# A change to a kernel

A Trainium2 kernel in raw Bass. Each change is traced through the code before it is run; then its result is given, and at the end why.

## The inputs

From the reference program:

~~~python
D_MODEL = 1024
BATCH = 1
SEQ = 512
DEPTH = 1
CHUNK = 64
EPS = 1e-6
FFN_DIM = 2816
GLA_HEADS = 4
GLA_DK = D_MODEL // 2
GLA_DV = D_MODEL
GLA_HK = GLA_DK // GLA_HEADS
GLA_HV = GLA_DV // GLA_HEADS
GLA_GK_RANK = 16
GLA_GATE_NORM = 16.0
SSM_D_INNER = 2 * D_MODEL
SSM_HEADDIM = 64
SSM_HEADS = SSM_D_INNER // SSM_HEADDIM
SSM_GROUPS = 8
SSM_HPG = SSM_HEADS // SSM_GROUPS
SSM_DSTATE = 128
SSM_CONV = 4
SSM_CONV_DIM = SSM_D_INNER + 2 * SSM_GROUPS * SSM_DSTATE
ATT_HEADS = 16
ATT_HD = D_MODEL // ATT_HEADS
ATT_W = ATT_HEADS * ATT_HD
ATT_LEFT_CHUNKS = 8
ATT_MAX_REL = 256
N_BRANCH = 3
IN_SIZES = (GLA_DK, GLA_DK, GLA_DV, GLA_DV, GLA_GK_RANK, SSM_D_INNER, SSM_CONV_DIM, SSM_HEADS, ATT_W, ATT_W, ATT_W, N_BRANCH * D_MODEL)
N_IN = sum(IN_SIZES)
kernel_name = 'hybrid_gla_ssd_chunkattn_macaron'
F32 = jnp.float32
~~~

The reference program's inputs, by name, type and shape:

~~~text
x: float32 [1, 512, 1024]
ffn1_norm: float32 [1, 1024]
ffn1_w_gate: float32 [1, 1024, 2816]
ffn1_w_up: float32 [1, 1024, 2816]
ffn1_w_down: float32 [1, 2816, 1024]
mix_norm: float32 [1, 1024]
w_in: float32 [1, 1024, 15408]
gla_w_gk: float32 [1, 16, 512]
gla_b_gk: float32 [1, 512]
gla_norm: float32 [1, 256]
ssm_conv_w: float32 [1, 4, 4096]
ssm_conv_b: float32 [1, 4096]
ssm_dt_bias: float32 [1, 32]
ssm_A_log: float32 [1, 32]
ssm_D: float32 [1, 32]
ssm_norm: float32 [1, 2048]
attn_rel_bias: float32 [1, 513, 16]
gate_bias: float32 [1, 3072]
w_branch_gla: float32 [1, 1024, 1024]
w_branch_ssm: float32 [1, 2048, 1024]
w_branch_attn: float32 [1, 1024, 1024]
w_out: float32 [1, 1024, 1024]
ffn2_norm: float32 [1, 1024]
ffn2_w_gate: float32 [1, 1024, 2816]
ffn2_w_up: float32 [1, 1024, 2816]
ffn2_w_down: float32 [1, 2816, 1024]
final_norm: float32 [1024]
~~~

## The kernel

This version passes the check below. Parts that the changes do not touch are left out, as marked.

~~~python
from contextlib import ExitStack
import numpy as np
import concourse.bass as bass
from concourse import mybir
F32 = mybir.dt.float32
F32R = mybir.dt.float32r
ALU = mybir.AluOpType
ACT = mybir.ActivationFunctionType
P = 128
T = 512
D = 1024
KT = D // P
# ... lines 13 to 20 left out
HS = NG * HPG
# ... lines 22 to 27 left out
SLAB = 1024
RING = 3
# ... lines 30 to 42 left out
N_SLABS = N_DOWN2 + 3 * KT
DOWN_K = ((0, 8), (8, 15), (15, 22))
W_SSM = 1
W_MERGE1 = W_SSM + 6 * NG
# ... lines 47 to 53 stand in the diff
C_DTB = C_ALOG + HS
NCST = C_DTB + HS
class At:
    def __init__(self, k, i=0, per=0):
        self.k, self.i, self.per = k, i, per
    def __add__(self, d):
        return At(self.k + d, self.i, self.per)
    @property
    def value(self):
        return self.k + self.per * self.i if self.per else self.k
    @property
    def slot(self):
        return self.k % RING
    @property
    def turn(self):
        return self.k // RING + ((self.per // RING) * self.i if self.per else 0)
    @property
    def free(self):
        return self.turn + 1
    @property
    def read(self):
        return self.turn + 2
ROUND = {
# ... lines 77 to 82 left out
    "vector": {
        "conv_const": 1, "group_const": 1, "group_norm": 1, "seg_ready": 1, "xdt_ready": 1, "xte_ready": 1, "cb_masked": 1,
        "m_ready": 1, "conv_done": 4, "ssm_chain": 13, "ssm_y": 4, "ssm_scaled": 2, "ssm_lo": 2,
# ... lines 86 to 98 left out
def after(name, r, j=0):
    return PER[name] * (r + 1) + j + 1
def last(name, r):
    return PER[name] * (r + 1) + PER[name] if not isinstance(r, int) or r >= 0 else PER[name]
def build(nc, a, out):
    ctx = ExitStack()
    with ctx:
# ... lines 106 to 109 left out
        UH = sb("UH", [P, KT, T], F32R, r)
        UL = sb("UL", [P, KT, T], F32R, r)
# ... lines 112 to 117 left out
        RAW = sb("RAW", [P, RING, SLAB])
# ... lines 119 to 133 left out
        WH, WL = (WH01, WH2), (WL01, WL2)
        cst = sb("cst", [P, NCST])
        ident = sb("ident", [P, P])
        ones = sb("ones", [P, P])
        upto_t = sb("upto_t", [P, P])
# ... lines 139 to 146 left out
        SC = sb("SC", [P, 32, HS])
# ... lines 148 to 175 left out
        XT = sb("XT", [P, 2, T], F32, w)
        BT = sb("BT", [P, T], F32, w)
        CT = sb("CT", [P, T], F32, w)
# ... lines 179 to 193 left out
        cum_turned = sb("cum_turned", [P, P], F32, prep)
# ... lines 195 to 248 left out
        I01 = ctx.enter_context(nc.psum_tensor("I01", [P, 2 * T], F32))
        I2 = ctx.enter_context(nc.psum_tensor("I2", [P, T], F32))
        I34 = ctx.enter_context(nc.psum_tensor("I34", [P, 2 * T], F32))
        kept_rows = nc.dram_tensor("kept_rows", (2, TT * HS, CH), F32, kind="Internal").ap()
        sems = {}
        def sem(name):
            sems[name] = ctx.enter_context(nc.semaphore(name))
            return sems[name]
        slab_landed = [sem(f"slab_landed{s}") for s in range(RING)]
        split_hi, split_lo, slab_done = sem("split_hi"), sem("split_lo"), sem("slab_done")
        g_free = [sem(f"g_free{s}") for s in range(3)]
        gate_scaled, gate_ready, gate_rms, hid_ready, hh_ready, hl_ready = (
            sem("gate_scaled"), sem("gate_ready"), sem("gate_rms"), sem("hid_ready"), sem("hh_ready"), sem("hl_ready"))
        h_updated, squared, acc_updated = sem("h_updated"), sem("squared"), sem("acc_updated")
        acc_clear = sem("acc_clear")
        norm_sums, norm_var, norm_rstd, norm_bc = (
            sem("norm_sums"), sem("norm_var"), sem("norm_rstd"), sem("norm_bc"))
        ut_ready, uh_ready, ul_ready = sem("ut_ready"), sem("uh_ready"), sem("ul_ready")
# ... lines 267 to 272 stand in the diff
        m_sum, m_final, mh_ready, ml_ready = sem("m_sum"), sem("m_final"), sem("mh_ready"), sem("ml_ready")
        out_ready, stored, last_done = sem("out_ready"), sem("stored"), sem("last_done")
        dt_act, dt_dve, dt_pe = sem("dt_act"), sem("dt_dve"), sem("dt_pe")
        rows_turned, rows_copied, rows_kept, rows_landed, decay_bounded = (
            sem("rows_turned"), sem("rows_copied"), sem("rows_kept"), sem("rows_landed"), sem("decay_bounded"))
        gk_act, gk_dve, gk_pe, gk_pool = sem("gk_act"), sem("gk_dve"), sem("gk_pe"), sem("gk_pool")
        bias_landed = [sem(f"bias_landed{s}") for s in range(2)]
        bias_masked = sem("bias_masked")
        taps = sem("taps")
        for group in ROUND.values():
            for name in group:
                sem(name)
# ... lines 285 to 292 left out
        def slab(W, n):
            o = SLAB * (n.slot % 2) + (TM_LATER if token_major(n) else 0)
            return W[n.slot // 2][:, o:o + SLAB]
        def update(c):
            bank, k = c % 2, c // 2 % 2
            return (I01, I34)[c // 4][:, bank * T + k * 256:bank * T + (k + 1) * 256]
# ... lines 299 to 305 left out
        def head_psum(e, col, width):
            if col < 2 * T:
                return (I01, I34)[e][:, col:col + width]
            return I2[:, 256 * e + col - 2 * T:256 * e + col - 2 * T + width]
        block = ctx.enter_context(nc.Block())
        @block.sync
        def _(sp):
            slabs = a["slabs"]
            def load(n):
                sp.dma_start(RAW[:, n.slot:n.slot + 1, :],
# ... lines 316 to 322 stand in the diff
            sp.wait_ge(x_landed[KT - 1], 16)
            load(At(2))
            sp.dma_start(cst[:, C_CONV:], a["cst"][:, C_CONV:]).then_inc(cst_rest, 16)
            sp.wait_ge(consts, N_CONSTS)
            for k in range(3):
                sp.dma_start(wgk_raw[32 * k:32 * k + 16, :], a["wgk"]).then_inc(wgk_landed, 16)
            with sp.Fori(1, N_SLABS // RING) as i:
                for j in range(RING):
                    n = At(j, i, RING)
                    sp.wait_ge(split_lo, n.value - (RING - 1))
                    load(n)
            for n in range(N_SLABS // RING * RING, N_SLABS):
                sp.wait_ge(split_lo, n - (RING - 1))
                load(At(n))
            for m in range(0, KT, 2):
                sp.wait_ge(out_ready, m + 2)
                sp.dma_start(out[:, m:m + 2, HALVES[0]], h[:, m:m + 2, HALVES[0]]).then_inc(stored, 16)
        @block.gpsimd
        def _(pool):
# ... lines 342 to 352 left out
            link(nc.gpsimd.memset(ident[:], 0.0))
            link(nc.gpsimd.affine_select(out=ident[:], in_=ident[:], compare_op=ALU.not_equal, fill=1.0, base=0,
                                         pattern=[[-1, P]], channel_multiplier=1))
            link(nc.gpsimd.affine_select(out=upto_t[:], in_=ones[:], compare_op=ALU.is_gt, fill=0.0, base=0,
                                         pattern=[[-1, P]], channel_multiplier=1))
            link(nc.gpsimd.memset(upto_t[CH:P, 0:CH], 0.0))
            link(nc.gpsimd.tensor_copy(after_r[:], upto_t[:]))
            link(nc.gpsimd.affine_select(out=upto_t[:], in_=ones[:], compare_op=ALU.is_ge, fill=0.0, base=0,
                                         pattern=[[1, P]], channel_multiplier=-1))
            link(nc.gpsimd.memset(upto_t[0:CH, CH:P], 0.0))
            link(nc.gpsimd.tensor_copy(causal[0:CH, :], upto_t[0:CH, 0:CH]))
            link(nc.gpsimd.tensor_copy(causal[CH:P, :], upto_t[CH:P, CH:P]))
# ... lines 365 to 394 left out
            nc.gpsimd.tensor_tensor(WGK[32:64, :], wgk_raw[32:64, :], WGK[32:64, :].bitcast(F32),
                                    ALU.subtract).then_inc(wgk_split, 1)
# ... lines 397 to 418 left out
        def _(pe):
            mm = nc.tensor.matmul
            pe.wait_ge(consts, 1)
            for _ in range(WARM):
                mm(I2[:, 0:P], ones[:], ones[:], start=True, stop=True)
            for name, k in ROUND["tensor"].items():
                pe.sem_inc(sems[name], k)
            def need_slab(n):
                pe.wait_ge(split_lo, n.value + 1)
            def blocks(dst, n, k0, k1, RH, RL, begin, end):
                ins = None
                for which, (W, R) in enumerate(((WH, RH), (WH, RL), (WL, RH))):
                    for k in range(k0, k1):
                        ins = mm(dst, slab(W, n)[:, (k - k0) * P:(k - k0 + 1) * P], R[:, k, :],
                                      start=begin and which == 0 and k == k0,
                                      stop=end and which == 2 and k == k1 - 1)
                return ins
            def fm(dst, n, RH, RL):
                need_slab(n)
# ... lines 438 to 443 stand in the diff
                which, k0 = piece // 2, piece % 2 * 4
                W, R = ((WH, RH), (WH, RL), (WL, RH))[which]
                for k in range(k0, k0 + 4):
                    ins = mm(dst, slab(W, n)[:, k * P:(k + 1) * P], R[:, k, :], start=piece == 0 and k == 0,
                             stop=piece == 5 and k == KT - 1)
                if piece == 5:
                    ins.then_inc(slab_done, 1)
            def fm_fresh(dst, n, stage, source=(UH, UL, uh_ready, ul_ready), before=None):
                RH, RL, hi_ready, lo_ready = source
                need_slab(n)
                for k in range(KT):
# ... lines 455 to 457 left out
                    mm(dst, slab(WH, n)[:, k * P:(k + 1) * P], RH[:, k, :], start=k == 0, stop=False)
                    mm(dst, slab(WL, n)[:, k * P:(k + 1) * P], RH[:, k, :], start=False, stop=False)
                    pe.wait_ge(lo_ready, 8 * stage + k + 1)
# ... lines 461 to 479 stand in the diff
                ins.then_inc(slab_done, 1)
# ... lines 481 to 491 stand in the diff
                if j == TT - 1 and which == 2:
                    ins.then_inc(slab_done, 2)
            def bank_free(wn):
                pe.wait_ge(g_free[wn.slot], wn.free)
            def bank_read(wn):
                pe.wait_ge(g_free[wn.slot], wn.read)
            def norm_total(k):
                pe.wait_ge(acc_updated, RES0 + 8 * k + 8)
                for j in range(TT):
                    ins = mm(I2[:, j:j + 1], acc[:, j * P:(j + 1) * P], ones[:, 0:1], start=True, stop=True)
                ins.then_inc(norm_sums, 1)
            def last_sums():
                pe.wait_ge(squared, 8 * 3 + KT + 1)
                for j in (0, 1):
                    ins = mm(G[:, 0, j:j + 1], sq[:, 1, 256 + j * P:256 + (j + 1) * P], ones[:, 0:1], start=False,
                             stop=True, skip_group_check=True)
                ins.then_inc(norm_sums, 1)
            def first_sums():
                pe.wait_ge(acc_updated, RES0 + 8 * 3 + KT)
                for j in (0, 1):
                    ins = mm(I2[:, j:j + 1], acc[:, j * P:(j + 1) * P], ones[:, 0:1], start=True, stop=True)
                ins.then_inc(norm_sums, 1)
                for j in (0, 1):
                    mm(G[:, 0, j:j + 1], acc[:, 256 + j * P:256 + (j + 1) * P], ones[:, 0:1], start=j == 0, stop=False,
                       skip_group_check=True)
            def keep_warm(count):
                for _ in range(count):
                    mm(I01[:, 0:P], ones[:], ones[:], start=True, stop=True)
            def spread_half(half_no):
                pe.wait_ge(norm_rstd, 4 + half_no)
                bank = (I34[:, T:2 * T], I01[:, 0:T])[half_no]
                for j in (0, 1):
                    ins = mm(bank[:, j * P:(j + 1) * P], rstd4[:, 2 * half_no + j:2 * half_no + j + 1].to_broadcast([P, P]),
                             ident[:], start=True, stop=True)
                ins.then_inc(norm_bc, 1)
            def last_half(half_no, steps):
                n0 = N_DOWN2 + 3 * (KT - 1)
                dst = (I01[:, T:T + 256], I34[:, 0:256])[half_no]
                for c, which in steps:
                    n, (k0, k1) = At(n0 + c), DOWN_K[c]
                    need_slab(n)
                    W, R = ((WH, HH), (WH, HL), (WL, HH))[which]
# ... lines 534 to 543 left out
            def ffn(f):
# ... lines 545 to 557 left out
                if f == 0:
# ... lines 559 to 567 left out
                    fm(I34[:, T:], n + 5, UH, UL)
# ... lines 569 to 572 left out
                else:
                    for piece in range(6):
                        fm_piece(G[:, (n + 1).slot, :], n + 1, UH, UL, piece)
                        if piece == 1:
# ... lines 577 to 581 left out
                def down(m, t, c, n):
                    if c == 0:
                        pe.wait_ge(h_updated, 8 * (0, 2)[f] + m + 1)
                    need_slab(n)
# ... lines 586 to 591 left out
                if f:
# ... lines 593 to 595 left out
                    steps = [(c, which) for c in range(3) for which in range(3)]
# ... lines 597 to 604 left out
            def dt_turn():
                bank_read(At(0))
                for j in range(TT):
                    ins = nc.tensor.transpose(I01[:, j * 32:(j + 1) * 32], dtv[LR_ROWS:P, j * P:(j + 1) * P],
                                              ident[LR_ROWS:P, LR_ROWS:P])
                ins.then_inc(dt_pe, 1)
# ... lines 611 to 616 stand in the diff
                    o = (T if c % 2 else 256) + 32 * (c // 2)
                    ins = mm(I34[:, o:o + 32], ones[half(c), :], SC[half(c), c // 2, :], start=True, stop=True)
                ins.then_inc(dt_pe, 1)
            def ssm_turn(g):
                pe.wait_ge(sems["conv_done"], last("conv_done", g))
                pe.wait_ge(sems["ssm_lo"], last("ssm_lo", g - 1))
                pe.wait_ge(sems["cb_masked"], last("cb_masked", g - 1))
                for j in range(TT):
                    for f in range(2):
                        nc.tensor.transpose(I01[:, j * 256 + f * P:j * 256 + (f + 1) * P],
                                            XT[:, f, j * P:(j + 1) * P], ident[:])
# ... lines 628 to 637 stand in the diff
                    ins = mm(I2[half(c), (c // 2) * CH:(c // 2 + 1) * CH], BT[:, c * CH:(c + 1) * CH],
                             CT[:, c * CH:(c + 1) * CH], start=True, stop=True)
                inc(ins, "cb_done")
                pe.wait_ge(sems["xte_ready"], after("xte_ready", g))
                pe.wait_ge(sems["xdt_ready"], after("xdt_ready", g))
                pe.wait_ge(sems["x_copied"], after("x_copied", g))
                for c in range(4):
# ... lines 645 to 651 stand in the diff
                             start=True, stop=True)
                inc(ins, "u_done")
            def ssm_intra(g):
                for j in range(TT):
                    for rr in range(HPG):
                        for s in (half(0), half(1)):
                            ins = mm(I01[s, j * 256 + rr * CH:j * 256 + (rr + 1) * CH], M[s, j, rr, :],
                                     XDT[s, j, rr * CH:(rr + 1) * CH], start=True, stop=True)
                inc(ins, "intra_done")
            def ssm_inter(g):
                pe.wait_ge(sems["ssm_chain"], last("ssm_chain", g))
                for c in range(NCH):
                    if c == NCH - 2:
                        pe.wait_ge(sems["m_ready"], after("m_ready", g))
                    ins = mm(I34[half(c), (c // 2) * 256:(c // 2 + 1) * 256], CT[:, c * CH:(c + 1) * CH],
                             SS[:, c, :], start=True, stop=True)
                inc(ins, "inter_done")
            def turn_back(src, dst, ready, g, done):
                for name in ready:
                    pe.wait_ge(sems[name], last(name, g))
                for f in range(2):
                    for j in range(TT):
                        ins = nc.tensor.transpose(dst[:, f * T + j * P:f * T + (j + 1) * P],
                                                  src[:, j, f * P:(f + 1) * P], ident[:])
                inc(ins, done)
            def project(n, wn, kinds, between):
                t = u = 0
                for kind in kinds:
                    if kind == "fm":
                        bank_free(wn + t)
                        fm(G[:, (wn + t).slot, :], n + t, NH, NL)
                        between.get(u, lambda: None)()
# ... lines 684 to 691 stand in the diff
            def output(n, wn, RH, RL):
                bank_free(wn)
                fm(G[:, wn.slot, :], n, RH, RL)
            def output_half(n, wn, half_no):
                if half_no == 0:
                    bank_free(wn)
                need_slab(n)
                blocks(G[:, wn.slot, :], n, half_no * KT, half_no * KT + KT, SH, SL, half_no == 0,
                       half_no == 1).then_inc(slab_done, 1)
            def output_part(n, wn, k0, k1, RH, RL, begin, end, block0=0):
                for which, (W, R) in enumerate(((WH, RH), (WH, RL), (WL, RH))):
                    for k in range(k0, k1):
                        b = block0 + k - k0
                        ins = mm(G[:, wn.slot, :], slab(W, n)[:, b * P:(b + 1) * P], R[:, k, :],
                                 start=begin and which == 0 and k == k0, stop=end and which == 2 and k == k1 - 1)
# ... lines 707 to 712 left out
            bank_free(wn)
            for piece in range(6):
                fm_piece(G[:, wn.slot, :], n, UH, UL, piece)
                if piece == 0:
                    norm_spread(1)
            bank_free(wn + 1)
            fm(G[:, (wn + 1).slot, :], n + 1, UH, UL)
            dt_turn()
            for t in (2, 3):
                bank_free(wn + t)
                fm(G[:, (wn + t).slot, :], n + t, UH, UL)
            bank_free(wn + 4)
            bank_free(wn + 5)
            for j in range(TT):
                tm_tile(n + 4, wn + 4, j, source=(UH, UL))
            dt_sums()
            pe.wait_ge(uh_ready, 24)
# ... lines 730 to 736 stand in the diff
                    0: lambda: ssm_turn(i), 1: lambda: ssm_cb_u(i), 3: lambda: (ssm_inter(i), ssm_intra(i)),
                    7: lambda: turn_back(Y, I01, ("ssm_scaled", "ssm_scaled_act"), i, "ssm_turned")})
            g = NG - 1
            n, wn = At(N_MERGE1), At(W_MERGE1)
            output(n, wn, NH, NL)
            ssm_turn(g)
            output_half(n + 1, wn + 1, 0)
            ssm_cb_u(g)
            output(n + 2, wn + 2, NH, NL)
            ssm_inter(g)
            ssm_intra(g)
            output_half(n + 3, wn + 3, 0)
            need_slab(n + 4)
            output_part(n + 4, wn + 1, KT, 2 * KT - 2, SH, SL, False, False)
            turn_back(Y, I01, ("ssm_scaled", "ssm_scaled_act"), g, "ssm_turned")
            need_slab(n + 5)
# ... lines 753 to 756 left out
            for hd in range(HG):
                dst = (I01[:, 0:T], I01[:, T:], I34[:, 0:T], I34[:, T:])[hd]
                ins = mm(dst, WGK[:, hd * P:(hd + 1) * P], LR[:], start=True, stop=True)
# ... lines 760 to 768 left out
            def gla_a(hd):
                pe.wait_ge(sems["gla_qh"], after("gla_qh", hd))
                bank_read(At(W_GLA + 6 * hd + 3))
                for c in range(NCH):
                    ins = mm(I2[half(c), (c // 2) * CH:(c // 2 + 1) * CH], KH[:, c * CH:(c + 1) * CH],
# ... lines 774 to 776 left out
                for j in range(TT):
                    ins = nc.tensor.transpose(I34[:, j * P:(j + 1) * P], KT_[:, j * P:(j + 1) * P], ident[:])
# ... lines 779 to 856 left out
            def att_pieces(q, begin, end):
                for k in range(begin, end):
# ... lines 859 to 865 left out
                    else:
                        n, wn = At(N_ATT + 6 * q + 4), At(W_ATT + 6 * q + 4)
                        if k == 24:
                            bank_free(wn)
                            bank_free(wn + 1)
# ... lines 871 to 873 left out
            for begin, end, then in (
                    (0, 6, lambda: gla_a(hd)), (6, 10, lambda: gla_u(hd)), (10, 18, lambda: gla_o(hd)),
                    (18, 28, lambda: turn_back(GO, I34, ("gla_o_ready",), hd, "gla_turned"))):
# ... lines 877 to 882 left out
            def merge2_piece(k):
                kind, n, wn = MERGE2_HEAD[k // 6][1], At(N_MERGE2 + k // 6), At(W_MERGE2 + k // 6)
                if k % 6 == 0:
                    bank_free(wn)
# ... lines 887 to 898 left out
            bank_free(wn)
            need_slab(n)
# ... lines 901 to 908 left out
            for m in range(1, KT):
                pe.wait_ge(h_updated, 8 + m + 1)
                fm(I01[:, (m % 2) * T:(m % 2 + 1) * T], At(N_OUT + m), MH, ML)
# ... lines 912 to 918 stand in the diff
            for m in range(X_BY_ACT):
                act.dma_start(h[:, m, :], a["x"][:, m, :]).then_inc(x_landed[m], 16)
            act.preload_act_table_set("silu_and_others")
# ... lines 922 to 926 left out
            def hi(n):
                if isinstance(n.value, int) and n.value >= N_SLABS:
                    return
                act.wait_ge(slab_landed[n.slot], 16 * n.turn + 16)
                if n.k >= RING:
                    act.wait_ge(slab_done, n.value - RING + 1)
                nc.scalar.copy(slab(WH, n), RAW[:, n.slot, :]).then_inc(split_hi, 1)
            def raw_hi(m, stage):
                k = (0, 1, None, 2)[stage]
                if k == 0:
                    act.wait_ge(x_landed[m], 16)
                else:
                    act.wait_ge(h_updated, RES0 + 8 * (k - 1) + m + 1)
                A(UH[:, bass.ds(m, 1), :].rearrange("p a t -> p (a t)"), h[:, bass.ds(m, 1), :].rearrange("p a t -> p (a t)"),
                  ACT.Copy, scale=cst[:, bass.ds((C_N1, C_NM, C_N2)[k] + m, 1)]).then_inc(uh_ready, 1)
# ... lines 942 to 953 left out
            def ffn(f):
# ... lines 955 to 957 left out
                def tile(ft, n, t, weights=True):
# ... lines 959 to 965 left out
                    nc.scalar.copy(HH[:, bass.ds(ft, 1), :].rearrange("p a t -> p (a t)"),
# ... lines 967 to 978 left out
                def down(m, n, t):
                    hi(n + 3)
                    hi(n + 4)
                    if f == 0:
                        act.wait_ge(acc_updated, 8 + m + 1)
                        raw_hi(m, 1)
# ... lines 985 to 1002 left out
            def dt_exp():
                act.wait_ge(cst_rest, 16)
                act.wait_ge(dt_dve, DT_ABS)
                A(dtw[:, 2, :], dtw[:, 1, :], ACT.Exp, scale=-1.0).then_inc(dt_act, 1)
# ... lines 1007 to 1013 stand in the diff
            def rows_load(g):
                for s in range(2):
                    row = kept_rows[s].rearrange("(j h) t -> j h t", h=HS)[:, bass.ds(HPG * g, HPG), :]
                    act.dma_start(cum_rows[half_rows(s), :].rearrange("p (j c) -> p j c", j=TT),
                                  row.rearrange("j r t -> j (r t)").unsqueeze(0).to_broadcast([CH, TT, HPG * CH])
                                  ).then_inc(rows_landed, 16)
# ... lines 1020 to 1025 left out
            def decay_exps():
                act.wait_ge(dt_pe, 2)
                flat = SC[:].rearrange("p r h -> p (r h)")
                nc.scalar.copy(flat[:, 24 * HS:28 * HS], I34[:, 0:128]).then_inc(dt_act, 1)
                A(flat[:, 12 * HS:16 * HS], I34[:, 0:128], ACT.Exp).then_inc(dt_act, 1)
                A(flat[:, 8 * HS:12 * HS], I34[:, 128:256], ACT.Exp).then_inc(dt_act, 1)
                for odd, src in enumerate((I34[:, 256:384], I34[:, T:T + 128])):
                    A(SC[:, 16 + odd:24:2, :], src.rearrange("p (c h) -> p c h", h=HS), ACT.Exp).then_inc(dt_act, 1)
            def conv_begin(p, t, n, wn, weights=True):
# ... lines 1035 to 1037 left out
                else:
                    act.wait_ge(slab_done, n.value + 1)
                act.wait_ge(sems["conv_const"], after("conv_const", p))
                act.wait_ge(sems["conv_done"], after("conv_done", p, t - 2))
# ... lines 1042 to 1051 left out
            def raw_z(n, wn):
                act.wait_ge(slab_done, n.value + 2)
# ... lines 1054 to 1061 left out
            def z_tanh(p, n, wn):
                act.wait_ge(slab_done, n.value + 2)
                act.wait_ge(sems["conv_done"], last("conv_done", p))
# ... lines 1065 to 1067 left out
            def ssm_copy_exp(g, n=None):
                act.wait_ge(sems["xb_turned"], after("xb_turned", g))
                act.wait_ge(sems["ssm_y"], last("ssm_y", g - 1))
                act.wait_ge(sems["group_norm"], after("group_norm", g))
                for rr in range(HPG):
                    ins = A(XD[:, :, rr * CH:(rr + 1) * CH],
                            I01[:].rearrange("p (j c) -> p j c", j=TT)[:, :, rr * CH:(rr + 1) * CH], ACT.Copy,
                            scale=ggrp[:, 2 + rr:3 + rr])
                inc(ins, "x_copied")
                act.wait_ge(sems["u_done"], last("u_done", g - 1))
                inc(nc.scalar.copy(BK[:].rearrange("p j c -> p (j c)"), I2[:]), "b_copied")
                if n is not None:
                    hi(n)
            def squares(src, dump, dst, name, g, scale=1.0):
                for j in range(TT):
                    act.wait_ge(sems[name], after(name, g, j - 1))
                    inc(A(dump[:], src(j), ACT.Square, scale=scale, accum_out=dst[:, j:j + 1]), name)
# ... lines 1085 to 1097 left out
            ssm_norm_cols = [ggrp[:, f:f + 1] for f in range(2)]
            gla_norm_cols = [cst[:, C_GN + f:C_GN + f + 1] for f in range(2)]
            def gate_tanh(wn, slot, n, col):
                act.wait_ge(slab_done, n.value + 1)
# ... lines 1102 to 1113 stand in the diff
                    hi(At(2))
            ffn(0)
            act.preload_act_table_set("exp_and_others")
            hi(At(N_SMALL + 3))
            hi(At(N_SMALL + 4))
            for m in range(KT):
# ... lines 1120 to 1122 left out
                nc.scalar.copy(NH[:, m, :], un[:, m, :]).then_inc(uh_ready, 1)
# ... lines 1124 to 1127 left out
            def ssm_first():
# ... lines 1129 to 1131 left out
                nc.scalar.copy(LR[:], dtv[0:LR_ROWS, :]).then_inc(lr_split, 1)
                conv_tanh(0, 0, wn)
                hi(n + 5)
                hi(n + 6)
                conv_begin(0, 2, n + 2, wn + 2)
                conv_tanh(0, 1, wn + 1)
# ... lines 1138 to 1155 stand in the diff
                    if first and t == 0:
                        hi(n + 3)
                    else:
                        conv_begin(p, t, n + t, wn + t, t > 0)
                    if t == 0 and not first:
                        ssm_copy_exp(inner, n + 3)
                    if first and t == 1:
                        decays_bound(0)
                        rows_load(1)
# ... lines 1165 to 1170 left out
                if not_last:
                    rows_load(p + 1)
# ... lines 1173 to 1185 left out
            ssm_copy_exp(g)
# ... lines 1187 to 1218 left out
            def gla_proj(p, n, wn, inner):
                act.wait_ge(slab_done, n.value + 1)
                act.wait_ge(sems["gla_qt"], last("gla_qt", p - 1))
                nc.scalar.copy(QR[:], G[:, wn.slot, :]).then_inc(g_free[wn.slot], 1)
# ... lines 1223 to 1227 left out
                act.wait_ge(slab_done, n.value + 3)
# ... lines 1229 to 1236 left out
                act.wait_ge(slab_done, n.value + 4)
                hi(n + 6)
                act.wait_ge(slab_done, n.value + 6)
# ... lines 1240 to 1258 left out
            def att_out(q, t, n, wn):
                act.wait_ge(slab_done, n.value + t + 1)
# ... lines 1261 to 1264 left out
            def att_v(q, n, wn):
                act.wait_ge(slab_done, n.value + 6)
# ... lines 1267 to 1356 left out
        def _(dve):
# ... lines 1358 to 1366 left out
            def lo(n):
                if isinstance(n.value, int) and n.value >= N_SLABS:
                    return
                dve.wait_ge(split_hi, n.value + 1)
                V.tensor_tensor(slab(WL, n), RAW[:, n.slot, :], slab(WH, n).bitcast(F32),
                                ALU.subtract).then_inc(split_lo, 1)
# ... lines 1373 to 1379 left out
            def raw_lo(m, stage):
                dve.wait_ge(uh_ready, 8 * stage + m + 1)
                col = (C_N1, C_NM, None, C_N2)[stage]
                V.scalar_tensor_tensor(tile_of(UL, m), tile_of(h, m), cst[:, bass.ds(col + m, 1)],
                                       tile_of(UH, m).bitcast(F32), ALU.mult, ALU.subtract).then_inc(ul_ready, 1)
            def norm_rms(k):
                dve.wait_ge(norm_sums, k + 1)
                V.tensor_scalar(var4[:, 0:TT], I2[:, 0:TT], 1.0 / D, EPS, ALU.mult, ALU.add).then_inc(norm_var, 1)
            def take_rms(k):
                dve.wait_ge(norm_bc, k + 1)
                V.tensor_copy(rms[:], I34[:, 0:T]).then_inc(rms_ready, 1)
# ... lines 1391 to 1410 left out
            def residual(m, k, n, bank, scale):
                dve.wait_ge(slab_done, n.value + 1)
                V.scalar_tensor_tensor(tile_of(h, m), I01[:, bank * T:(bank + 1) * T], scale, tile_of(h, m),
                                       ALU.mult, ALU.add).then_inc(h_updated, 1)
            def ffn(f):
                n0, nd = (N_FFN1, N_DOWN1) if f == 0 else (N_FFN2, N_DOWN2)
                def tile(ft, n, t):
                    first = isinstance(ft, int) and ft == 0
# ... lines 1419 to 1429 left out
                    dve.wait_ge(slab_done, n.value + 1)
# ... lines 1431 to 1434 left out
                    dve.wait_ge(slab_done, n.value + 2)
                    V.tensor_tensor(hid[:, t, :], up, hid[:, t, :], ALU.mult).then_inc(hid_ready, 1)
                    dve.wait_ge(hh_ready, FT * f + ft + 1)
                    V.tensor_tensor(tile_of(HL, ft), hid[:, t, :], tile_of(HH, ft).bitcast(F32),
                                    ALU.subtract).then_inc(hl_ready, 1)
# ... lines 1440 to 1483 left out
            def dt_reciprocal():
                dve.wait_ge(dt_act, 1)
# ... lines 1486 to 1488 left out
            def dt_softplus():
# ... lines 1490 to 1504 left out
                dve.wait_ge(dt_act, 2)
# ... lines 1506 to 1508 left out
            def dt_to_end():
                dve.wait_ge(dt_act, 7)
                te = SC[:, 8:12, :].rearrange("p j h -> p (j h)")
                V.tensor_tensor(te, te, SC[:, 4:8, :].rearrange("p j h -> p (j h)"), ALU.mult).then_inc(dt_dve, 1)
                V.memset(SS[:, 0, :], 0.0).then_inc(dt_dve, 1)
                dve.wait_ge(dt_dve, DA_READY + 2)
            def raw_evict(t, n, wn):
                dve.wait_ge(slab_done, n.value + 1)
                V.tensor_tensor(raw_x(t), G[:, wn.slot, :], rms[:], ALU.mult).then_inc(g_free[wn.slot], 1)
            def norm_mixer():
# ... lines 1519 to 1521 left out
                def scaled_lo(m):
                    dve.wait_ge(uh_ready, 16 + m + 1)
                    V.tensor_tensor(NL[:, m, :], un[:, m, :], NH[:, m, :].bitcast(F32),
                                    ALU.subtract).then_inc(ul_ready, 1)
# ... lines 1526 to 1555 left out
                V.tensor_tensor(LR[64:LR_ROWS, :], dtv[64:LR_ROWS, :], LR[64:LR_ROWS, :].bitcast(F32),
                                ALU.subtract).then_inc(lr_ready, 1)
# ... lines 1558 to 1591 left out
            def conv_silu(p, t):
# ... lines 1593 to 1598 left out
                dst = (XT[:, 0, :], XT[:, 1, :], BT[:], CT[:])[t]
                inc(V.scalar_tensor_tensor(dst, TH[:, t % 2, :], 1.0, CV[:, t % 2, :], ALU.add, ALU.mult), "conv_done")
# ... lines 1601 to 1645 left out
            def ssm_y(g):
# ... lines 1647 to 1649 left out
                inc(V.tensor_tensor(heads(yf), heads(I34[:]), rows(3), ALU.mult), "ssm_y")
# ... lines 1651 to 1662 left out
            def evict_lo(src, dH, dL, k0, scale, hi_name, g, name):
                for f in range(2):
                    dve.wait_ge(sems[hi_name], after(hi_name, g, f))
                    inc(V.scalar_tensor_tensor(tile_of(dL, k0 + f), src[:, f * T:(f + 1) * T], scale[f],
                                               tile_of(dH, k0 + f).bitcast(F32), ALU.mult, ALU.subtract), name)
            def take_output(wn, gate_wn, n, slot, nt):
                dve.wait_ge(g_free[gate_wn.slot], gate_wn.read)
                dve.wait_ge(slab_done, n.value + 1)
                dst = gate_th[:, slot, :] if nt is None else tile_of(merged, nt)
                V.scalar_tensor_tensor(dst, gate_th[:, slot, :], 1.0, G[:, wn.slot, :],
                                       ALU.add, ALU.mult).then_inc(g_free[wn.slot], 1)
            def merge2_part(nt, kind, n, wn, gate_wn):
# ... lines 1675 to 1681 left out
                if kind == 3:
                    dve.wait_ge(mh_ready, nt + 1)
                    V.scalar_tensor_tensor(tile_of(ML, nt), tile_of(merged, nt), 0.5, tile_of(MH, nt).bitcast(F32),
                                           ALU.mult, ALU.subtract).then_inc(ml_ready, 1)
                lo(n + 3)
            def merge2_head(k):
                nt, kind = MERGE2_HEAD[k]
                gate = MERGE2_HEAD.index((nt, kind - kind % 2))
                merge2_part(nt, kind, At(N_MERGE2 + k), At(W_MERGE2 + k), At(W_MERGE2 + gate))
# ... lines 1691 to 1701 stand in the diff
            for m in range(2, KT):
                accumulate(m, 0, m % 4)
                if m == 3:
# ... lines 1705 to 1722 left out
            def first_z():
                for s in range(2):
                    z = ZS[:, 2 * s:2 * s + 2, :]
                    dve.wait_ge(sems["z_tanh"], after("z_tanh", 0, s))
                    V.scalar_tensor_tensor(z, Y[:, 2 * s:2 * s + 2, :], 1.0, z, ALU.add, ALU.mult).then_inc(z_gated, 1)
                dve.wait_ge(z_gated, 2)
            def ssm_round(p, n, wn, inner):
                first = isinstance(p, int)
                if not first:
# ... lines 1732 to 1742 stand in the diff
                        ssm_m(inner)
# ... lines 1744 to 1752 stand in the diff
                z_silu(p, wn + 4)
                lo(n + 7)
                evict_lo(I01, SH, SL, 2 * inner, ssm_norm_cols, "ssm_hi", inner, "ssm_lo")
# ... lines 1756 to 1784 left out
            for hd in range(HG):
                src = (I01[:, 0:T], I01[:, T:], I34[:, 0:T], I34[:, T:])[hd]
# ... lines 1787 to 1800 left out
            for hd in range(HG):
                dve.wait_ge(gk_act, 2 * hd + 2)
                V.scalar_tensor_tensor(TB[:, hd % 2, :], BB[:, hd, :], 0.0, EX[:, hd, :], ALU.min,
                                       ALU.subtract).then_inc(gk_dve, 1)
# ... lines 1805 to 1812 left out
            def gla_proj(p, n, wn, inner):
# ... lines 1814 to 1830 left out
                dve.wait_ge(slab_done, n.value + 4)
# ... lines 1832 to 1898 left out
            def att_qk_lo(q, t):
                n, wn = At(N_ATT + 6 * q + t), At(W_ATT + 6 * q + t)
                kind, f = t % 2, t // 2
                dve.wait_ge(slab_done, n.value + 1)
                dve.wait_ge(sems["att_qk_hi"], after("att_qk_hi", q, t))
                V.scalar_tensor_tensor((AQL, AKL)[kind][:, f, :], G[:, wn.slot, :], (ATT_SCALE, 1.0)[kind],
                                       (AQH, AKH)[kind][:, f, :].bitcast(F32), ALU.mult,
                                       ALU.subtract).then_inc(g_free[wn.slot], 1)
# ... lines 1907 to 1923 left out
            evict_lo(I34, GH, GL, 2 * hd, gla_norm_cols, "gla_hi", hd, "gla_lo")
            for q in range(NQ):
                n = At(N_ATT + 6 * (q + 1))
                for f in range(2):
# ... lines 1928 to 1942 left out
                    elif q + 1 == NQ:
# ... lines 1944 to 1952 left out
            for m in range(KT):
                residual(m, 2, At(N_OUT + m), m % 2, 1.0)
                raw_lo(m, 3)
                lo(At(N_OUT + m + 3))
                accumulate(m, 2, m % 2)
# ... lines 1958 to 1964 stand in the diff
P_OFF = {3: 0, 2: 512, 0: 896, 1: 1024}
def score_order():
    starts = []
    for e, tiles in enumerate(((3, 2, 1, 0), (1, 3, 2, 0))):
        at = 0
        for i in tiles:
            for which in range(3):
                starts.append((at, e, i, which))
                at += (i + 1) * P
    return tuple((e, i, which) for at, e, i, which in sorted(starts, key=lambda s: s[:2]))
# ... lines 1975 to 1980 left out
def tm_slabs(w):
    t = w.reshape(2, 4, P, -1, 256).transpose(3, 0, 2, 1, 4)
    return np.ascontiguousarray(t).reshape(-1, P, SLAB)
def down_slabs(w):
    t = fm_slabs(w)
    out = np.zeros((t.shape[0], 3, P, SLAB), np.float32)
    for c, (k0, k1) in enumerate(DOWN_K):
        out[:, c, :, 0:(k1 - k0) * P] = t[:, :, k0 * P:k1 * P]
    return out.reshape(-1, P, SLAB)
def interleave(*parts):
    return np.concatenate(parts, axis=1).reshape(-1, P, SLAB)
def lay_out(i):
# ... lines 1993 to 2000 left out
    gate = fm_slabs(gates).reshape(3, KT, 1, P, SLAB)
    def rounds(s, n):
        return s.reshape(n, -1, P, SLAB)
    xb = fm_slabs(xbc)
    aq_s, ak_s = rounds(fm_slabs(aq), NQ), rounds(fm_slabs(ak), NQ)
    ws = fm_slabs(i["w_branch_ssm"][0]).reshape(KT, P, 2, SLAB).transpose(0, 2, 1, 3)
# ... lines 2007 to 2024 left out
    slabs = np.concatenate(stream)
# ... lines 2026 to 2062 left out
~~~

## The check

Each version is built for the chip and then run in the instruction-level simulator with its race detector on. The run must end, and the outputs must be finite and agree with the reference within bounds. A version can fail by a data race, a semaphore race, a deadlock, NaN or inf, wrong values, a read of memory that it has not written, or a refusal by the build. The simulator fills memory that was never written with NaN and refuses most reads of bytes that still belong to an earlier tile.

## Change 1, to the kernel above

~~~diff
--- before.py
+++ after.py
@@ -47,7 +47,7 @@
 W_GLA = W_MERGE1 + 2 * KT
 W_ATT = W_GLA + 6 * HG
 W_MERGE2 = W_ATT + 6 * NQ
-AHEAD = 1
+FIRST_PIECE = 2
 MERGE2_HEAD = ((0, 0), (0, 1), (0, 2), (1, 0), (1, 1), (1, 2), (0, 3), (1, 3))
 C_N1, C_NM, C_N2, C_NF, C_GN, C_GB, C_GATE, C_CONV, C_GRP = 0, 8, 16, 24, 32, 34, 38, 64, 224
 C_ALOG = C_GRP + 6 * NG
@@ -267,6 +267,8 @@
         rms_ready, raw_taps, z_scaled, z_gated = (
             sem("rms_ready"), sem("raw_taps"), sem("z_scaled"), sem("z_gated"))
         x_landed = [sem(f"x_landed{m}") for m in range(KT)]
+        first_landed, first_hi, first_lo, second_hi = (
+            sem("first_landed"), sem("first_hi"), sem("first_lo"), sem("second_hi"))
         cst_landed, cst_rest, wgk_landed, wgk_split, lr_split = (
             sem("cst_landed"), sem("cst_rest"), sem("wgk_landed"), sem("wgk_split"), sem("lr_split"))
         consts, half_bias, lr_ready = sem("consts"), sem("half_bias"), sem("lr_ready")
@@ -316,7 +318,9 @@
                              slabs[bass.ds(n.value, 1)].rearrange("s p c -> p s c")
                              ).then_inc(slab_landed[n.slot], 16)
             sp.dma_start(cst[:, 0:C_CONV], a["cst"][:, 0:C_CONV]).then_inc(cst_landed, 16)
-            load(At(0))
+            cut = FIRST_PIECE * P
+            sp.dma_start(RAW[:, 0, 0:cut], slabs[0, :, 0:cut]).then_inc(first_landed, 16)
+            sp.dma_start(RAW[:, 0, cut:SLAB], slabs[0, :, cut:SLAB]).then_inc(slab_landed[0], 16)
             for m in range(X_BY_ACT, KT):
                 sp.dma_start(h[:, m, :], a["x"][:, m, :]).then_inc(x_landed[m], 16)
             load(At(1))
@@ -438,6 +442,8 @@
                 blocks(dst, n, 0, KT, RH, RL, True, True).then_inc(slab_done, 1)
             def fm_piece(dst, n, RH, RL, piece, fresh=False):
                 if fresh and piece == 0:
+                    pe.wait_ge(second_hi, 1)
+                if fresh and piece == 1:
                     pe.wait_ge(split_hi, n.value + 1)
                 if piece == (4 if fresh else 0):
                     need_slab(n)
@@ -461,19 +467,17 @@
                     ins = mm(dst, slab(WH, n)[:, k * P:(k + 1) * P], RL[:, k, :], start=False, stop=k == KT - 1)
                 ins.then_inc(slab_done, 1)
             def fm_first(dst, n):
-                pe.wait_ge(split_hi, n.value + 1)
-                for k in range(AHEAD):
+                for k in range(KT):
+                    if k == 0:
+                        pe.wait_ge(first_hi, 1)
+                    elif k == FIRST_PIECE:
+                        pe.wait_ge(split_hi, n.value + 1)
                     pe.wait_ge(uh_ready, k + 1)
                     mm(dst, slab(WH, n)[:, k * P:(k + 1) * P], UH[:, k, :], start=k == 0, stop=False)
-                for k in range(AHEAD):
-                    pe.wait_ge(ul_ready, k + 1)
-                    mm(dst, slab(WH, n)[:, k * P:(k + 1) * P], UL[:, k, :], start=False, stop=False)
-                need_slab(n)
-                for k in range(AHEAD):
-                    mm(dst, slab(WL, n)[:, k * P:(k + 1) * P], UH[:, k, :], start=False, stop=False)
-                for k in range(AHEAD, KT):
-                    pe.wait_ge(uh_ready, k + 1)
-                    mm(dst, slab(WH, n)[:, k * P:(k + 1) * P], UH[:, k, :], start=False, stop=False)
+                    if k == 0:
+                        pe.wait_ge(first_lo, 1)
+                    elif k == FIRST_PIECE:
+                        need_slab(n)
                     mm(dst, slab(WL, n)[:, k * P:(k + 1) * P], UH[:, k, :], start=False, stop=False)
                     pe.wait_ge(ul_ready, k + 1)
                     ins = mm(dst, slab(WH, n)[:, k * P:(k + 1) * P], UL[:, k, :], start=False, stop=k == KT - 1)
@@ -481,11 +485,12 @@
             def tm_tile(n, wn, j, thirds=range(3), source=(NH, NL)):
                 if j == 0 and thirds[0] == 0:
                     need_slab(n)
-                    need_slab(n + 1)
                 dst = G[:, (wn + j // 2).slot, (j % 2) * 256:(j % 2 + 1) * 256]
                 for which in thirds:
                     U, W = ((source[0], WH), (source[1], WH), (source[0], WL))[which]
                     for k in range(KT):
+                        if j == 0 and which == 0 and k == 4:
+                            need_slab(n + 1)
                         ins = mm(dst, U[:, k, j * P:(j + 1) * P],
                                  slab(W, n + k // 4)[:, (k % 4) * 256:(k % 4 + 1) * 256],
                                  start=which == 0 and k == 0, stop=which == 2 and k == KT - 1)
@@ -611,6 +616,7 @@
             def dt_sums():
                 pe.wait_ge(dt_dve, DA_READY)
                 da = SC[:, 0:4, :].rearrange("p j h -> p (j h)")
+                mm(I2[:, P:2 * P], da, upto_t[:], start=True, stop=True).then_inc(rows_turned, 1)
                 mm(I34[:, 0:128], upto_t[:], da, start=True, stop=True)
                 mm(I34[:, 128:256], after_r[:].bitcast(F32), da, start=True, stop=True)
                 for c in range(NCH):
@@ -628,10 +634,6 @@
                 for j in range(TT):
                     ins = nc.tensor.transpose(I2[:, j * P:(j + 1) * P], BT[:, j * P:(j + 1) * P], ident[:])
                 inc(ins, "xb_turned")
-            def rows_turn():
-                pe.wait_ge(dt_act, 7)
-                nc.tensor.transpose(I34[:, 0:P], SC[:, 24:28, :].rearrange("p j h -> p (j h)"),
-                                    ident[:]).then_inc(rows_turned, 1)
             def ssm_cb_u(g):
                 pe.wait_ge(sems["b_copied"], after("b_copied", g))
                 for c in range(NCH):
@@ -645,7 +647,6 @@
                     ins = mm(update(c), BK[half(c), c // 2, :], XTE[half(c), c // 2, :],
                              start=True, stop=True)
                 inc(ins, "u_done")
-                pe.wait_ge(rows_copied, 1)
                 pe.wait_ge(sems["ssm_y"], after("ssm_y", g - 1, 0))
                 for c in range(4, 7):
                     ins = mm(update(c), BK[half(c), c // 2, :], XTE[half(c), c // 2, :],
@@ -684,8 +685,9 @@
                         t, u = t + 1, u + 1
                     else:
                         bank_free(wn + t)
-                        bank_free(wn + t + 1)
                         for j in range(TT):
+                            if j == 2:
+                                bank_free(wn + t + 1)
                             tm_tile(n + t, wn + t, j)
                             between.get(u + j, lambda: None)()
                         t, u = t + 2, u + 4
@@ -730,7 +732,7 @@
             pe.wait_ge(ul_ready, 24)
             SSM_KINDS = ("fm", "fm", "fm", "fm", "tm")
             project(At(N_SSM + 6), At(W_SSM + 6), SSM_KINDS, {
-                0: lambda: (ssm_turn(0), rows_turn()), 1: lambda: ssm_cb_u(0), 3: lambda: (ssm_inter(0), ssm_intra(0)),
+                0: lambda: ssm_turn(0), 1: lambda: ssm_cb_u(0), 3: lambda: (ssm_inter(0), ssm_intra(0)),
                 7: lambda: turn_back(Y, I01, ("ssm_scaled", "ssm_scaled_act"), 0, "ssm_turned")})
             with pe.Fori(1, NG - 1) as i:
                 project(At(N_SSM + 6, i, 6), At(W_SSM + 6, i, 6), SSM_KINDS, {
@@ -912,7 +914,7 @@
             ffn(1)
             keep_warm(4)
             last_sums()
-            keep_warm(7)
+            keep_warm(5)
             spread_half(1)
         @block.scalar
         def _(act):
@@ -1007,7 +1009,7 @@
                 A(minus_a[:], cst[:, C_ALOG:C_ALOG + HS], ACT.Exp).then_inc(dt_act, 1)
             def rows_keep():
                 act.wait_ge(rows_turned, 1)
-                nc.scalar.copy(cum_turned[:], I34[:, 0:P]).then_inc(rows_copied, 1)
+                nc.scalar.copy(cum_turned[:], I2[:, P:2 * P]).then_inc(rows_copied, 1)
                 act.wait_ge(rows_copied, 1)
                 act.dma_start(kept_rows.rearrange("s q t -> q s t"),
                               cum_turned[:].rearrange("q (s t) -> q s t", t=CH)).then_inc(rows_kept, 16)
@@ -1102,12 +1104,18 @@
                 A(gate_th[:, slot, :], G[:, wn.slot, :], ACT.Tanh, bias=half_gate_bias[:, bass.ds(col, 1)],
                   scale=0.5).then_inc(g_free[wn.slot], 1)
             act.wait_ge(cst_landed, 16)
-            for m in range(AHEAD):
+            cut = FIRST_PIECE * P
+            raw_hi(0, 0)
+            act.wait_ge(first_landed, 16)
+            nc.scalar.copy(slab(WH, At(0))[:, 0:cut], RAW[:, 0, 0:cut]).then_inc(first_hi, 1)
+            raw_hi(1, 0)
+            act.wait_ge(slab_landed[0], 16)
+            nc.scalar.copy(slab(WH, At(0))[:, cut:SLAB], RAW[:, 0, cut:SLAB]).then_inc(split_hi, 1)
+            for m in range(2, KT):
                 raw_hi(m, 0)
-            hi(At(0))
-            for m in range(AHEAD, KT):
-                raw_hi(m, 0)
-            hi(At(1))
+            act.wait_ge(slab_landed[1], 16)
+            nc.scalar.copy(slab(WH, At(1))[:, 0:T], RAW[:, 1, 0:T]).then_inc(second_hi, 1)
+            nc.scalar.copy(slab(WH, At(1))[:, T:SLAB], RAW[:, 1, T:SLAB]).then_inc(split_hi, 1)
             for m in range(KT):
                 square(m, 0, m % 4)
                 if m == 3:
@@ -1138,18 +1146,17 @@
                 conv_begin(0, 3, n + 3, wn + 3)
                 hi(n + 7)
                 conv_tanh(0, 2, wn + 2)
+                rows_keep()
                 decay_exps()
                 conv_tanh(0, 3, wn + 3)
+                act.wait_ge(rows_kept, 16)
+                rows_load(0)
                 conv_begin(1, 0, n + 6, wn + 6, False)
                 raw_z(n + 4, wn + 4)
-                rows_keep()
-                act.wait_ge(sems["conv_done"], last("conv_done", 0))
+                ssm_copy_exp(0, n + 8)
                 for s in range(2):
                     act.wait_ge(z_scaled, 2 * s + 2)
                     inc(A(Y[:, 2 * s:2 * s + 2, :], ZS[:, 2 * s:2 * s + 2, :], ACT.Tanh, scale=0.5), "z_tanh")
-                ssm_copy_exp(0, n + 8)
-                act.wait_ge(rows_kept, 16)
-                rows_load(0)
             def ssm_round(p, n, wn, inner, not_last=True):
                 first = isinstance(p, int) and p == 1
                 for t in range(4):
@@ -1691,11 +1698,18 @@
             dve.wait_ge(cst_landed, 16)
             V.tensor_scalar(half_gate_bias[:], cst[:, C_GATE:C_GATE + 3 * KT], 0.5, None,
                             ALU.mult).then_inc(half_bias, 1)
-            for m in range(AHEAD):
+            cut = FIRST_PIECE * P
+            raw_lo(0, 0)
+            dve.wait_ge(first_hi, 1)
+            V.tensor_tensor(slab(WL, At(0))[:, 0:cut], RAW[:, 0, 0:cut], slab(WH, At(0))[:, 0:cut].bitcast(F32),
+                            ALU.subtract).then_inc(first_lo, 1)
+            raw_lo(1, 0)
+            dve.wait_ge(split_hi, 1)
+            V.tensor_tensor(slab(WL, At(0))[:, cut:SLAB], RAW[:, 0, cut:SLAB], slab(WH, At(0))[:, cut:SLAB].bitcast(F32),
+                            ALU.subtract).then_inc(split_lo, 1)
+            for m in range(2, KT):
                 raw_lo(m, 0)
-            lo(At(0))
-            for m in range(AHEAD, KT):
-                raw_lo(m, 0)
+            dve.wait_ge(second_hi, 1)
             lo(At(1))
             dve.wait_ge(squared, 2)
             V.tensor_tensor(acc[:], sq[:, 0, :], sq[:, 1, :], ALU.add).then_inc(acc_updated, 2)
@@ -1732,11 +1746,14 @@
                     conv_consts(p)
                     group_norm(inner)
                 for t in range(4):
+                    if t == 2 and first:
+                        lo(n + 5)
                     if t or not first:
                         conv_taps(p, t, n + t, wn + t)
                     if t == 0 and not first:
                         ssm_x(inner)
-                    lo(n + t + 3)
+                    if t != 2 or not first:
+                        lo(n + t + 3)
                     if t == 1:
                         ssm_cb(inner)
                         ssm_chain(inner)
@@ -1744,9 +1761,9 @@
                     conv_silu(p, t)
                     if t == 0 and first:
                         decay_logs(0)
-                    if t == 1 and first:
-                        first_z()
                     if t == 2:
+                        if first:
+                            first_z()
                         ssm_y(inner)
                 decay_logs(p)
                 ssm_scale(inner)
@@ -1958,7 +1975,7 @@
             ffn(1)
 N_CONSTS = 13
 DT_ABS, DA_READY = 2, 18
-WARM = 13
+WARM = 11
 X_BY_ACT = 2
 HALVES = (slice(0, 256), slice(256, T))
 GK_EVICTED = 2 * HG
~~~

### Trace

1. The hunks, in order.
- `AHEAD = 1` becomes `FIRST_PIECE = 2`, so `cut` = 256.
- New semaphores `first_landed`, `first_hi`, `first_lo`, `second_hi`.
- SP: slab 0 loads in two DMAs, `RAW[:, 0, 0:256]` on `first_landed` and `RAW[:, 0, 256:1024]` on `slab_landed[0]`.
- `fm_piece`, fresh: piece 0 waits on `second_hi`, piece 1 on `split_hi`.
- `fm_first`: one loop over k, gated by `first_hi`, `first_lo`, `split_hi`, `need_slab`.
- `tm_tile`: `need_slab(n + 1)` moves to j = 0, which = 0, k = 4.
- `dt_sums`: new matmul into `I2[:, P:2 * P]`, incrementing `rows_turned`.
- `rows_turn` (transpose into `I34[:, 0:P]`, wait `dt_act` 7) removed.
- `ssm_cb_u`: wait on `rows_copied` removed.
- `project`: `bank_free(wn + t + 1)` moves to j = 2.
- The call of `rows_turn` removed; `keep_warm(7)` becomes 5.
- `rows_keep` reads `I2[:, P:2 * P]`.
- ACT start: `hi(At(0))` and `hi(At(1))` each become two copies.
- `ssm_first`: `rows_keep`, `rows_load(0)`, `ssm_copy_exp(0, n + 8)` move earlier; a `conv_done` wait removed.
- DVE start: `lo(At(0))` split in two; wait on `second_hi`.
- DVE `ssm_round`, first round: `lo(n + 5)` before `conv_taps` at t = 2; `first_z` moves to t = 2.
- `WARM` 13 becomes 11.

2. Slab 0. Each of the two DMAs has its own semaphore, waited at 16. ACT copies columns 0:256 after `first_landed` and increments `first_hi`, then 256:1024 after `slab_landed[0]` and increments `split_hi` to 1. `slab_landed[0]` still gets 16 for turn 0, so `16 * n.turn + 16` = 32 holds for slab 3. DVE forms WL 0:256 after `first_hi` and 256:1024 after `split_hi` 1. In `fm_first`, k = 0, 1 read columns 0:256 behind `first_hi` and `first_lo`; k = 2..7 read 256:1024 behind `split_hi` 1 and `split_lo` 1. All 24 products appear, with start at k = 0 and stop on the last.

3. Is `RAW[:, 0, 0:256]` refilled by slab 3 too early? SP waits `split_lo` ≥ 3 − 2 = 1. That increment sits on the second DVE half. The first DVE half precedes it on the same queue, with `raw_lo(1, 0)` between, and it waited on `first_hi`, which covers ACT's read. The Trainium skill, page "PSUM — Partial Sum Buffer", calls the ScalarE and VectorE queues strict FIFO; the refill therefore leans on queue order for one read. The refill of WH slot 0 in `hi(At(3))` waits `slab_done` ≥ 1, on the last matmul of `fm_first`.

4. Slab 1. `second_hi` covers WH columns 0:512; piece 0 has which = 0, k0 = 0 and reads k = 0..3, columns 0:512. Piece 1 reads 512:1024 behind `split_hi` ≥ n + 1 = 2. Pieces 2 and 3 reread both halves; piece 4 takes `need_slab`. DVE waits `second_hi` 1, then `split_hi` 2 inside `lo`, so both halves of WH are ordered before the subtract. The fresh call is left out; the counts fit n = 1.

5. `tm_tile`. At j = 0, which = 0, k = 0..3 read `slab(WH, n)`; k = 4 is the first read of slab n + 1, directly behind the moved wait. WL of n + 1 is read later, at which = 2. The call in `att_pieces` is left out; the moved test fires on the same first third as the old one.

6. `project`. `dst` uses slot `wn + j // 2`, so j = 0, 1 write slot wn + t and j = 2, 3 write wn + t + 1, behind the moved `bank_free`. A wait moved later adds no cycle.

7. Value of the new matmul. `upto_t` as lhsT gives cum[t, q] = Σ_s upto_t[s, t]·da[s, q]. With `da` as lhsT the result is out[q, t] = Σ_s da[s, q]·upto_t[s, t], the transpose that `rows_turn` produced from `SC[:, 24:28, :]`. The old transpose into `I34[:, 0:P]` fixes 4·HS = 128, so M = 128, N = 128, fp32 SBUF operands, output inside one bank.

8. Is `I2` free when the matmul writes it? The earlier users printed are `norm_total(1)` writing `I2[:, 0:4]` and `norm_rms` reading them. The body of `norm_spread` is left out; `raw_evict` consumes `rms` long before `DA_READY`. The matmul itself waits `dt_dve` ≥ 18. No printed reader of `I2` stands open at that point.

9. Is ACT's read of `I2[:, P:2 * P]` finished before PE rewrites it? The next writer is `ssm_turn(0)`, transposing BT into all of `I2`, behind `conv_done` ≥ `last("conv_done", 0)` = 4 + 4 = 8, the `conv_silu(0, 3)` increment. That op reads `TH[:, 1, :]`, written by `conv_tanh(0, 3, wn + 3)`; its wait lines are left out. On ACT the order is `rows_keep()`, `decay_exps()`, `conv_tanh(0, 3, …)`, and `rows_keep` holds `act.wait_ge(rows_copied, 1)`. The chain copy → tanh → silu → `ssm_turn(0)` closes the hazard. During the copy PE writes `I34` and G, other banks.

10. Removed waits. `rows_copied` in `ssm_cb_u` guarded `I34[:, 0:P]`, no longer read by `rows_keep`. The `dt_act` 7 wait also ordered `decay_exps`' reads of `I34` before `update(4..6)`. The same chain now does so: `decay_exps` precedes `conv_tanh(0, 3)`, and `xte_ready` depends on `dt_to_end`, which waits `dt_act` 7.

11. Deadlock on ACT? `rows_keep` needs `dt_sums`, as `decay_exps` right after it already does. `ssm_copy_exp(0, n + 8)` needs `xb_turned`, from PE after `fm` of slab N_SSM + 6 and `conv_done` 8; it previously came after the tanh loop, which needs only `z_scaled`. `hi(n + 8)` needs `slab_done` ≥ n + 6 and a load gated by `split_lo` ≥ n + 6. `first_z` moves later on DVE, to t = 2, so `ssm_x`, `ssm_cb` and `ssm_m` no longer wait on `z_tanh`. `lo(n + 5)` needs the matching `hi`, issued in ACT's round at t = 2; the order of that `hi` against the raw eviction in `conv_begin` is left out.

12. Removed `conv_done` wait before the tanh writes to `Y`. `ssm_copy_exp(0, …)` now precedes them and waits `xb_turned`, which PE raises after waiting `conv_done` 8. The order is kept transitively. `ssm_y` follows `first_z` at t = 2, so Y is consumed before it is rewritten.

13. Earlier `rows_load(0)`. `kept_rows` is written by the DMA counted on `rows_kept`, waited at 16. The write to `cum_rows` is now issued before `raw_z` and without the wait for `conv_done` 8; whether `cum_rows` shares bytes with the `prep` buffers is left out. `rows_load(1)` still follows `decays_bound(0)`, leaving the `rows_landed` sequence unchanged.

14. `WARM` and `keep_warm` change only the count of dummy matmuls.

15. Weighing. No printed line yields a certain fault. The riskiest new access is ACT's read of `I2[:, P:2 * P]` against `ssm_turn(0)`, closed by `act.wait_ge(rows_copied, 1)` ahead of `conv_tanh(0, 3, wn + 3)`. Remaining exposure is a possible race at the early `cum_rows` write, then a cycle at `lo(n + 5)`. The version is expected to pass.

Verdict before the run: it passes the check (chance of passing: 66 in 100).

### Result

The version passed the check.

## Why change 1 passed

A near version failed with a data race:

~~~text
PsumBankConflict: PSUM bank conflict (core 0): Activation READ(I34) and the earlier PE WRITE(I34) both use PSUM bank 7, partitions 0-31, and nothing orders them: the earlier instruction is PE instruction #1842 and engine Activation is only synchronized with PE instructions through #1832.
Prior Instruction I-1146 :  PE Matmult out=[dt.float32@I34_set+608:[[1024, 128], [1, 32]]] in=[dt.float32@SC_set+65632:[[1024, 64], [1, 32]], dt.float32@ones_set+8192:[[128, 64], [1, 128]]] start_tensor_calc=True stop_tensor_calc=True tile_size=(64, 128) tile_position=(64, 0)  update:S[dt_pe]++1
[cut]
~~~

From that version to this one:

~~~diff
--- before.py
+++ after.py
@@ -617,5 +617,5 @@
                 pe.wait_ge(dt_dve, DA_READY)
                 da = SC[:, 0:4, :].rearrange("p j h -> p (j h)")
-                mm(I34[:, 640:768], da, upto_t[:], start=True, stop=True).then_inc(rows_turned, 1)
+                mm(I2[:, P:2 * P], da, upto_t[:], start=True, stop=True).then_inc(rows_turned, 1)
                 mm(I34[:, 0:128], upto_t[:], da, start=True, stop=True)
                 mm(I34[:, 128:256], after_r[:].bitcast(F32), da, start=True, stop=True)
@@ -1010,5 +1010,5 @@
             def rows_keep():
                 act.wait_ge(rows_turned, 1)
-                nc.scalar.copy(cum_turned[:], I34[:, 640:640 + P]).then_inc(rows_copied, 1)
+                nc.scalar.copy(cum_turned[:], I2[:, P:2 * P]).then_inc(rows_copied, 1)
                 act.wait_ge(rows_copied, 1)
                 act.dma_start(kept_rows.rearrange("s q t -> q s t"),
~~~

The weakest point is where the new matmul in `dt_sums` puts its output. It increments `rows_turned` before the other matmuls of `dt_sums` run, so ACT's copy in `rows_keep` can overlap them. Those matmuls write both banks of `I34`: with `o = (T if c % 2 else 256) + 32 * (c // 2)`, odd c writes columns 512 to 639.

The near version placed the output at `I34[:, 640:768]`. Those columns are disjoint from 512:640 but lie in the same bank. The message names I-1146, a write at `I34_set+608` carrying the `dt_pe` increment; 608 = 512 + 32·3, so c = 7. The ACT read is not named. It is likely the `cum_turned` copy, which waits only on `rows_turned`: #1832 plus two matmuls plus eight gives #1842.

The rule comes from the Trainium skill, page "PSUM — Partial Sum Buffer": two engines on one bank and quadrant collide even at different addresses. The message agrees.

`I2[:, P:2 * P]` keeps the copy in a bank that no later matmul of `dt_sums` writes. `decay_exps` still reads `I34`, protected by `act.wait_ge(dt_pe, 2)`. The next printed PE write of `I2`, in `ssm_turn(0)`, waits on `conv_done` 8. A run on the chip: not run.

The trace in hindsight. The forecast was right. Step 9 decided it: it noted that during the copy PE writes `I34` and G, other banks, which is the condition the near version broke. It gave that one clause and stated no bank rule, weighting the later rewrite by `ssm_turn(0)` instead. One sentence of step 11 is false: it says that moving `first_z` means `ssm_x`, `ssm_cb` and `ssm_m` no longer wait on `z_tanh`, but in the old code `ssm_cb` and `ssm_m` already stood ahead of `first_z` at t = 1, and the loop calls `ssm_x` only when `not first`; among the printed lines the move puts `lo(n + 5)`, `conv_taps` and `conv_silu` of t = 2 ahead of `first_z`. Step 8's list of earlier `I2` users is also incomplete: it leaves out the printed `WARM` matmuls into `I2[:, 0:P]`, which PE itself issues. Steps 4, 5, 8, 9, 10, 11 and 13 rested on left-out lines: the fresh `fm_piece` call, the `att_pieces` call, `norm_spread`, the waits of `conv_silu`, the link from `xte_ready` to `dt_to_end`, the order around `lo(n + 5)`, and the placement of `cum_rows`. The pass settles, in the simulator only, the doubts over the early `cum_rows` write and a cycle at `lo(n + 5)`.

To carry over. When a matmul signals its reader early while more matmuls follow on PE, list the PSUM banks those later matmuls write with nothing ordering them after the reader, and check that the reader's bank is not among them; disjoint columns in one bank and quadrant still collide.
